# A change to a kernel

A Trainium2 kernel in Tile. Each change is traced through the code before it is run; then its result is given, and at the end why.

## The inputs

From the reference program:

~~~python
D_MODEL = 2048
BATCH = 1
SEQ = 256
DEPTH = 1
MEM_LEN = 256
EPS = 1e-6
DN_HEADS = 8
DN_DK = 128
DN_DV = 128
DN_CONV = 4
DN_CHUNK = 64
SWA_HEADS = 8
SWA_KV_HEADS = 2
SWA_DH = 64
WINDOW = 128
SB_HEADS = 4
SB_DH = 128
SB_BLOCK = 128
X_HEADS = 4
X_DH = 128
D_FF = 4096
FFN_CONV = 3
N_BRANCH = 3
DN_QK_WIDTH = DN_HEADS * DN_DK
DN_WIDTH = DN_HEADS * DN_DV
SWA_WIDTH = SWA_HEADS * SWA_DH
SWA_KV_WIDTH = SWA_KV_HEADS * SWA_DH
SB_WIDTH = SB_HEADS * SB_DH
X_WIDTH = X_HEADS * X_DH
IN_SIZES = (2 * DN_QK_WIDTH + DN_WIDTH, DN_WIDTH, DN_HEADS, DN_HEADS, SWA_WIDTH, 2 * SWA_KV_WIDTH, 3 * SB_WIDTH, N_BRANCH * D_MODEL)
IN_COLS = sum(IN_SIZES)
N_MIXERS = 3
N_HEADS = 16
HEAD_DIM = D_MODEL // N_HEADS
D_FF_2 = 4 * D_MODEL
CONV_WIDTH = 31
MOBA_BLOCK = 256
MOBA_TOPK = 3
MOBA_Q_CHUNK = 16
FOX_Q_BLOCK = 128
NORM_EPS = 1e-6
NEG_INF = -1e30
LAYER_MIXERS = tuple(i % N_MIXERS for i in range(DEPTH))
N_CONV = LAYER_MIXERS.count(0)
N_MOBA = LAYER_MIXERS.count(1)
def setup_inputs(seed=0):
    out = dict(first_inputs(seed))
    for name, value in second_inputs(seed + 1).items():
        if name != "x":
            out[name + "_2"] = value
    return out
def setup_inputs(seed=0):
    import zlib
    import numpy as np
    out = dict(_drawn_inputs(seed))
    spreads = {}
    factors = {'norm_mix': 3.388,
     'dn_norm': 8.0,
     'swa_sinks': 29.897,
     'norm_xattn': 8.0,
     'norm_mem': 8.0,
     'norm_ffn': 3.843,
     'norm1_g_2': 4.765,
     'norm2_g_2': 3.184,
     'conv_b_in_2': 4.668,
     'conv_ln_g_2': 4.112,
     'conv_ln_b_2': 4.734,
     'conv_b_out_2': 3.021,
     'conv_dw_b_2': 7.448}
    for name, (base, spread) in spreads.items():
        noise = np.random.default_rng([zlib.crc32(name.encode()), seed]).standard_normal(out[name].shape)
        drawn = base * np.exp(spread * noise) if base else spread * noise
        out[name] = jnp.asarray(drawn.astype(out[name].dtype))
    for name, factor in factors.items():
        out[name] = (out[name] * factor).astype(out[name].dtype)
    return out
~~~

## The kernel

This version passes the check below. Parts that the changes do not touch are left out, as marked.

~~~python
import math
from contextlib import ExitStack
import numpy as np
import concourse.bass as bass
import concourse.tile as tile
from concourse import mybir
F32 = mybir.dt.float32
F32R = mybir.dt.float32r
AF = mybir.ActivationFunctionType
ALU = mybir.AluOpType
AX = mybir.AxisListType
PSUM = bass.MemoryType.PSUM
D = 2048
T = 256
EPS = 1e-6
SWA_ORDER = [0, 4, 1, 5, 2, 6, 3, 7]
PAR = {}
_at = 0
for _n, _c in [
    ("nxat", 16), ("nmem", 16), ("nffn", 16), ("nfin", 16), ("dnconv", 96), ("dnnorm", 1),
    ("ffnconv", 192), ("n1", 16), ("n2", 16), ("b_in", 32), ("dww", 496), ("dwb", 16), ("lng", 16),
    ("lnb", 16), ("bout", 16), ("modb", 96), ("c", 16), ("alog", 8), ("dtb", 8), ("sinks", 8),
# ... lines 23 to 25 left out
NPAR = _at
CST = {}
# ... lines 28 to 31 left out
NCST = _at
# ... lines 33 to 40 left out
def shape_constants():
    a = np.zeros((128, NCST), np.float32)
    b = np.zeros((128, NCS1), np.float32)
    def put(arr, table, name, val):
        o, c = table[name]
        arr[:, o : o + c] = np.asarray(val, np.float32).reshape(128, c)
# ... lines 47 to 54 left out
    put(a, CST, "fold", np.tile(np.eye(32), (4, 1)))
# ... lines 56 to 59 left out
    for l in range(5):
        s = 1 << l
        lvl[:, l] = (r // (2 * s) == c // (2 * s)) & ((r // s) % 2 == 0) & ((c // s) % 2 == 1)
    put(b, CS1, "lvl", lvl)
    put(b, CS1, "causal", (c >= r) * 128.0 ** -0.5)
    big = 1e30
    q = p[:, None]
    d0 = q - p[None, :]
    put(b, CS1, "dist0", np.where(d0 >= 0, d0, big))
    d1 = q + 128 - np.arange(256)[None, :]
    put(b, CS1, "dist1", np.where((d1 >= 0) & (d1 < 128), d1, big))
    diag = np.where(p[:, None] < p[None, :], 0.0, -big)
    put(b, CS1, "negm", np.concatenate([diag, np.zeros((128, 128)), diag], 1))
    put(b, CS1, "rtri", p[:, None] >= p[None, :])
    return a, b
def build(tc, I, out, dbg=None, stop=None):
    nc = tc.nc
    V, A, G, PE, SY = nc.vector, nc.scalar, nc.gpsimd, nc.tensor, nc.sync
    MUL, ADD, SUB, MAX, MIN = ALU.mult, ALU.add, ALU.subtract, ALU.max, ALU.min
    dbg = dbg or {}
    root = ExitStack()
    def open_pool(name, bufs=1, space=None, stack=root, reuse=True):
        kw = dict(name=name, bufs=bufs)
        if space is not None:
            kw["space"] = space
        elif reuse:
            kw["reuse_waits"] = "tile"
        return stack.enter_context(tc.tile_pool(**kw))
    def dump(name, ap):
        if name in dbg:
            SY.dma_start(dbg[name], ap)
    def f(ap):
        return ap.bitcast(F32)
    def bc(ap, n):
        return ap.unsqueeze(1).to_broadcast([ap.shape[0], n, ap.shape[1]])
    def bcl(ap, n):
        return ap.unsqueeze(2).to_broadcast([ap.shape[0], ap.shape[1], n])
    cp = open_pool("cp")
    ring = open_pool("ring")
    pp = open_pool("pp", space=PSUM)
    sm1 = ExitStack()
    pmain = open_pool("pmain", space=PSUM, stack=sm1)
    par = cp.tile([128, NPAR], F32, name="par")
    cst = cp.tile([128, NCST], F32, name="cst")
    def P(name, i=0, n=1):
        o = PAR[name][0] + i
        return par[:, o : o + n]
    def C0(name):
        o, c = CST[name]
        return cst[:, o : o + c]
    ident, ones = C0("ident"), C0("ones")
    ones_r = cp.tile([128, 128], F32R, name="ones_r")
    K_EPS, K_LNS, K_LNH = (C0("k")[:, i : i + 1] for i in range(3))
    XA = cp.tile([128, 2, 16, 258], F32R, name="XA")
    H = cp.tile([128, 16, 256], F32, name="H")
    def rstd_tile(name):
        return cp.tile([128, 256], F32, name=name, tag="rstd", bufs=2)
    def side(name, shape=(128, 512)):
        return pp.tile(list(shape), F32, name=name, tag="side", bufs=3)
    def main(name):
        return pmain.tile([128, 2, 256], F32, name=name, tag="main", bufs=3)
    def att(name):
        return pmain.tile([128, 512], F32, name=name, tag="att", bufs=2)
    class Stream:
        def __init__(self):
            self.n, self.early, self.then = 0, {}, {}
        def ahead(self, ap):
            self.early[self.key(ap)] = self.sub(ap)
        def key(self, ap):
            return ap.tensor.name, ap.offset
        def sub(self, ap):
            if self.key(ap) in self.early:
                return self.early.pop(self.key(ap))
            i = self.n
            self.n += 1
            raw = ring.tile([128, 4, 256], F32, name=f"raw{i}", tag="raw", bufs=RAW)
            self.load = SY.dma_start(raw.rearrange("p a b -> p (a b)"), ap)
            hi = ring.tile([128, 4, 256], F32R, name=f"whi{i}", tag="whi", bufs=HI)
            lo = ring.tile([128, 4, 256], F32R, name=f"wlo{i}", tag="wlo", bufs=LO)
            A.copy(hi, raw)
            V.tensor_tensor(lo, raw, f(hi), op=SUB)
            self.then.pop(i, lambda: None)()
            return hi, lo
    RAW, HI, LO = 4, 3, 3
    W = Stream()
    def unit(ps, w, subs, X, kt0=0, n=256, wide=True):
        one = ps.shape[2] <= 256
        if wide and not one:
            for si, s in enumerate(subs):
                hi, lo = W.sub(w[s])
                for q in range(4):
                    kt = kt0 + si * 4 + q
                    both = X(slice(0, 2), kt)[:, :, :256]
                    for j in range(2):
                        wh, wl = hi[:, q, j * 128 : j * 128 + 128], lo[:, q, j * 128 : j * 128 + 128]
                        PE.matmul(ps[:, j].rearrange("p (a b) -> p a b", a=2), wh, both, start=si == 0 and q == 0, stop=False)
                        PE.matmul(ps[:, j, :256], wl, both[:, 0], start=False, stop=si == len(subs) - 1 and q == 3)
            U = W.spare(f"wide{W.n}")
            A.copy(U, ps[:, :, 256:])
            V.tensor_tensor(ps[:, :, :256], ps[:, :, :256], U, op=ADD)
            return
        for si, s in enumerate(subs):
            hi, lo = W.sub(w[s])
            for q in range(4):
                kt = kt0 + si * 4 + q
                st = si == 0 and q == 0
                sp = si == len(subs) - 1 and q == 3
                xh, xl = X(0, kt)[:, :n], X(1, kt)[:, :n]
                for j in range(2):
                    wh, wl = hi[:, q, j * 128 : j * 128 + 128], lo[:, q, j * 128 : j * 128 + 128]
                    PE.matmul(ps[:, j, :n], wh, xh, start=st and not (one and j), stop=False)
                    PE.matmul(ps[:, j, :n], wh, xl, start=False, stop=False)
                    PE.matmul(ps[:, j, :n], wl, xh, start=False, stop=sp and (j == 1 or not one))
    def unit_tok(ps, w, subs, X):
        for si, s in enumerate(subs):
            hi, lo = W.sub(w[s])
            for q in range(4):
                kt = si * 4 + q
                st, sp = kt == 0, kt == len(subs) * 4 - 1
                for t in range(2):
                    xh, xl = (X(i, kt)[:, t * 128 : t * 128 + 128] for i in range(2))
                    PE.matmul(ps[:, t, :256], xh, hi[:, q], start=st and t == 0, stop=False)
                    PE.matmul(ps[:, t, :256], xh, lo[:, q], start=False, stop=False)
                    PE.matmul(ps[:, t, :256], xl, hi[:, q], start=False, stop=sp and t == 1)
    def of(t):
        return lambda i, kt: t[:, i, kt, :]
    def split_scaled(dst, kt, src, g):
        A.activation(dst[:, 0, kt, :256], src, AF.Copy, scale=g)
        V.scalar_tensor_tensor(dst[:, 1, kt, :256], src, g, f(dst[:, 0, kt, :256]), op0=MUL, op1=SUB)
    class Stats:
        def __init__(self, pool, name, tag="sacc", sqtag="ssq", engine=None, bufs=2):
            self.pool, self.name, self.n, self.sqtag, self.engine = pool, name, 0, sqtag, engine
            self.bufs = bufs
            self.acc = pool.tile([128, 2, 256], F32, name=name + "_acc", tag=tag, bufs=1)
        def add(self, src, scale=None):
            if self.n == 0:
                sq = self.acc
            else:
                sq = self.pool.tile([128, 2, 256], F32, name=f"{self.name}_sq{self.n}", tag=self.sqtag, bufs=self.bufs)
            if self.engine is not None:
                self.engine.tensor_tensor(sq, src, src, op=MUL)
            elif scale is None:
                A.activation(sq, src, AF.Square)
            else:
                for j in range(2):
                    A.activation(sq[:, j], src[:, j], AF.Square, scale=scale[j])
            if self.n:
                G.tensor_tensor(self.acc, self.acc, sq, op=ADD)
            self.n += 1
        def total(self):
            ps = side(self.name + "_ps")
            hi = self.pool.tile([128, 2, 256], F32R, name=self.name + "_hi", tag=self.sqtag, bufs=self.bufs)
            lo = self.pool.tile([128, 2, 256], F32R, name=self.name + "_lo", tag=self.sqtag, bufs=self.bufs)
            A.copy(hi, self.acc)
            V.tensor_tensor(lo, self.acc, f(hi), op=SUB)
            for i in range(4):
                PE.matmul(ps[:, :256], ones_r, (hi, lo)[i // 2][:, i % 2], start=i == 0, stop=i == 3)
            return ps[:, :256]
        def token_columns(self, dst):
            ps = side(self.name + "_pc")
            for t in range(2):
                for j in range(2):
                    PE.matmul(ps[:, t : t + 1], self.acc[:, j, t * 128 : t * 128 + 128], ones[:, :1], start=j == 0, stop=j == 1)
            self.rsqrt(dst, ps[:, :2], 1.0 / D)
        def rsqrt(self, dst, src, scale):
            A.activation(dst, src, AF.Ln, bias=K_EPS, scale=scale)
            A.activation(dst, dst, AF.Exp, scale=-0.5)
        def rstd(self, dst):
            self.rsqrt(dst, self.total(), 1.0 / D)
            return dst
    s1 = ExitStack()
    p1 = open_pool("p1", stack=s1)
    p1b = open_pool("p1b", stack=s1)
    cs1 = p1b.tile([128, NCS1], F32, name="cs1")
    nmix = p1.tile([128, 16], F32, name="nmix")
    def C1(name):
        o, c = CS1[name]
        return cs1[:, o : o + c]
    A.preload_act_table_set("natural_log_exp_and_others")
    wi = I["w_in"]
    stx = Stats(p1, "stx", "X", "sil", G, 3)
    SY.dma_start(nmix, I["nmix"])
    rx = rstd_tile("rx")
    rxt = p1.tile([128, 2], F32, name="rxt")
    def load_x(i):
        hb = H[:, 2 * i : 2 * i + 2, :]
        SY.dma_start(hb, I["xT"][:, 2 * i : 2 * i + 2, :])
        for kt in (2 * i, 2 * i + 1):
            split_scaled(XA, kt, H[:, kt, :], nmix[:, kt : kt + 1])
    def rest():
        load_x(7)
        W.ahead(wi[17][0])
        with tc.issue_after(W.load.ins):
            SY.dma_start(cst, I["cst"])
            A.copy(ones_r, ones)
            SY.dma_start(par, I["par"])
        for i in range(8):
            stx.add(H[:, 2 * i : 2 * i + 2, :])
        stx.rstd(rx)
        stx.token_columns(rxt)
    for i in range(7):
        load_x(i)
        if i % 2 and i < 6:
            W.ahead(wi[16][i // 2])
    W.then[3] = rest
    XAf = of(XA)
    Y = H
    def scaled(dst, ps, r):
        V.tensor_tensor(dst, ps[:, :, :256], bc(r, 2), op=MUL)
    def log_exp_next():
        tc.keep_in_program_order(A.preload_act_table_set("natural_log_exp_and_others"))
    def sigmoid_into(dst, x):
        A.activation(dst, x, AF.Exp, scale=-1.0)
        V.tensor_scalar(dst, dst, 3e38, None, op0=MIN)
        A.activation(dst, dst, AF.Ln, bias=1.0)
        A.activation(dst, dst, AF.Exp, scale=-1.0)
    def silu_into(dst, x, y, name):
        e = p1.tile([128, 2, 256], F32, name=name + "_e", tag="sil", bufs=3)
        sigmoid_into(e, x)
        V.tensor_tensor(dst, x, e, op=MUL)
    def dn_unit(u, blocks, dst, name):
        ps = main(name)
        unit(ps, wi[u], range(4), XAf)
        U = p1.tile([128, 2, 259], F32, name=name + "_u", tag="cu", bufs=2)
        G.memset(U[:, :, 0:3], 0.0)
        scaled(U[:, :, 3:259], ps, rx)
        acc = p1.tile([128, 2, 256], F32, name=name + "_a", tag="ca", bufs=2)
        more = p1.tile([128, 2, 256], F32, name=name + "_m", tag="sil", bufs=3)
        for j, b in enumerate(blocks):
            A.activation(acc[:, j], U[:, j, 0:256], AF.Copy, scale=P("dnconv", b * 4))
            A.activation(more[:, j], U[:, j, 1:257], AF.Copy, scale=P("dnconv", b * 4 + 1))
        G.tensor_tensor(acc, acc, more, op=ADD)
        for j, b in enumerate(blocks):
            for w in range(2, 4):
                V.scalar_tensor_tensor(acc[:, j], U[:, j, w : w + 256], P("dnconv", b * 4 + w), acc[:, j], op0=MUL, op1=ADD)
        silu_into(dst, acc, None, name)
    def column_sums(ps, src, hi, lo):
        A.copy(hi, src)
        G.tensor_tensor(lo, src, f(hi), op=SUB)
        PE.matmul(ps, ones_r, hi, start=True, stop=False)
        PE.matmul(ps, ones_r, lo, start=False, stop=True)
    def unit_length(q, name):
        flat = q.rearrange("p w c -> p (w c)")
        sq = p1.tile([128, 512], F32, name=name + "_s", tag="sil", bufs=3)
        hi = p1.tile([128, 512], F32R, name=name + "_h", tag="sil", bufs=3)
        lo = p1.tile([128, 512], F32R, name=name + "_l", tag="ca", bufs=2)
        G.tensor_tensor(sq, flat, flat, op=MUL)
        ps = side(name)
        column_sums(ps, sq, hi, lo)
        rs = p1.tile([128, 512], F32, name=name + "_r", tag="sil", bufs=3)
        A.activation(rs, ps, AF.Ln, bias=K_EPS)
        A.activation(rs, rs, AF.Exp, scale=-0.5)
        V.tensor_tensor(flat, flat, rs, op=MUL)
    def dn_project(gr, fill=iter(())):
        qk = p1.tile([128, 4, 2, 256], F32, name=f"qk{gr}", tag="qk", bufs=2)
        v = p1.tile([128, 4, 256], F32, name=f"v{gr}", tag="v", bufs=2)
# ... lines 316 to 327 left out
    def dn_core(gr, qk, v):
        n_ = f"g{gr}"
        hs = slice(4 * gr, 4 * gr + 4)
        def tmp(name, shape, tag, bufs=1, dtype=F32):
            return p1.tile(list(shape), dtype, name=name + n_, tag=tag, bufs=bufs)
        GB = []
# ... lines 334 to 344 left out
        E = tmp("E", (128, 2, 4, 128), "E")
        ET = tmp("ET", (128, 2, 4, 128), "ET")
        V.tensor_scalar(E, D1, 0.0, None, op0=MAX)
        V.tensor_scalar(ET, D1, 0.0, None, op0=MIN)
# ... lines 349 to 383 left out
        X = tmp("X", (128, 8, 128), "X")
        VV = tmp("VV", (128, 8, 128), "VV")
# ... lines 386 to 418 left out
            def tiles(name):
                return [side(f"{name}{c}{o.start}{n_}")[o].rearrange("p (m c) -> p m c", m=512 // c)[:, :8] for o in ups]
# ... lines 421 to 425 left out
            for o, pr in zip(ups, tiles("py")):
# ... lines 427 to 437 left out
        ps = side("wt" + n_)
# ... lines 439 to 442 left out
        S = tmp("S", (128, 4, 128), "kbg")
        for t in range(2):
# ... lines 445 to 448 left out
            for h in range(4):
                PE.matmul(pr[:, h], VV[:, t * 4 + h], vb[:, t, h], start=True, stop=t == 0)
                if t:
                    PE.matmul(pr[:, h], qk[:, h, 1, cs], S[:, h], start=False, stop=True)
            V.tensor_copy(vn, pr)
            ps = side(f"po{t}{n_}")
            po = ps.rearrange("p (h i) -> p h i", h=4)
            for h in range(4):
                if t:
                    PE.matmul(po[:, h], S[:, h], qk[:, h, 0, cs], start=True, stop=False)
                PE.matmul(po[:, h], vn[:, h], ET8[:, t * 4 + h], start=t == 0, stop=True)
            A.copy(v[:, :, cs], po)
# ... lines 461 to 467 left out
    def dn_finish(gr, v):
        n_ = f"f{gr}"
        hs = slice(4 * gr, 4 * gr + 4)
        def tmp(name, shape, tag, dtype=F32):
            return p1.tile(list(shape), dtype, name=name + n_, tag=tag)
        rs = tmp("ors", (128, 4, 256), "t4")
        sq = tmp("osq", (128, 4, 256), "kbg")
        hi = tmp("osqh", (128, 4, 256), "kdec", F32R)
        lo = tmp("osql", (128, 4, 256), "vb", F32R)
        G.tensor_tensor(sq, v, v, op=MUL)
        for i in range(2):
            ps = side(f"on{i}{n_}")
            column_sums(ps, *(x[:, 2 * i : 2 * i + 2].rearrange("p a b -> p (a b)") for x in (sq, hi, lo)))
            r2 = rs[:, 2 * i : 2 * i + 2].rearrange("p a b -> p (a b)")
            A.activation(r2, ps, AF.Ln, bias=K_EPS, scale=1.0 / 128)
# ... lines 483 to 485 left out
    def z_units():
        for i in range(4):
            ps = main(f"z{i}")
            unit(ps, wi[12 + i], range(4), XAf)
            U = p1.tile([128, 2, 256], F32, name=f"z{i}_u", tag="ca", bufs=2)
            scaled(U, ps, rx)
            silu_into(Y[:, 2 * i : 2 * i + 2], U, None, f"z{i}")
    sixw = p1b.tile([128, 6, 256], F32, name="swa6", tag="six", bufs=2)
    for i in range(3):
        ps = main(f"swa{i}")
        unit(ps, wi[16 + i], range(4), XAf)
        if i == 1:
# ... lines 498 to 503 left out
    def swa_attention():
        six = sixw
        vtok = p1b.tile([128, 2, 128], F32, name="swavt")
        ps = att("swavtp")
# ... lines 508 to 510 left out
        for t in range(2):
            nk = 128 * (t + 1)
            dist = C1(f"dist{t}")
            for u in range(2):
                n_ = f"{t}{u}"
                pu = slice(64 * u, 64 * u + 64)
                s = p1b.tile([128, 4, 256], F32, name="s" + n_, tag="sw", bufs=3)
# ... lines 518 to 525 left out
                mx = p1b.tile([128, 4, 4], F32, name="mx" + n_, tag="mx", bufs=2)
# ... lines 527 to 538 left out
                pT = p1b.tile([128, 2, 4, 128], F32, name="pT" + n_, tag="sw", bufs=3)
# ... lines 540 to 550 left out
    def sb_units(hh):
        six = p1b.tile([128, 6, 256], F32, name=f"sb6{hh}", tag="six", bufs=2)
        for i in range(2):
            ps = main(f"sbqk{hh}{i}")
            unit(ps, wi[19 + 2 * hh + i], range(4), XAf)
            scaled(six[:, 2 * i : 2 * i + 2], ps, rx)
        ps = main(f"sbv{hh}")
        unit_tok(ps, wi[23 + hh], range(4), XAf)
        for t in range(2):
            A.activation(six[:, 4 + t], ps[:, t, :256], AF.Copy, scale=rxt[:, t : t + 1])
        return six
    def sb_attention(hh):
        six = sb_units(hh)
        for i in range(2):
# ... lines 565 to 569 left out
            zt = p1b.tile([128, 2, 384], F32, name="zt" + n_, tag="sw", bufs=3)
# ... lines 571 to 577 left out
            ps = att("sr" + n_)
            PE.matmul(ps[:, 0:384], C1("rtri"), e, start=True, stop=False)
            PE.matmul(ps[:, 128:256], ones, e[:, 256:384], start=False, stop=True)
            V.tensor_tensor(zm, zm, ps[:, :384], op=SUB)
            A.activation(zm, zm, AF.Exp)
            yield
            ps = att("so" + n_)
            PE.matmul(ps[:, 0:256], six[:, 4, i * 128 : i * 128 + 128], zm[:, 0:256], start=True, stop=False)
            PE.matmul(ps[:, 128:256], six[:, 5, i * 128 : i * 128 + 128], zm[:, 256:384], start=False, stop=True)
            A.copy(Y[:, 12 + 2 * hh + i], ps[:, :256])
            yield
    def weave(*chains):
        chains = list(chains)
        while chains:
            chains = [c for c in chains if next(c, c) is not c]
    def chain(*parts):
        for p in parts:
            yield from p
    pab = main("pab")
    for si in range(2):
        hi, lo = (w.rearrange("p a b -> p (a b)").rearrange("p (k m) -> p k m", m=128) for w in W.sub(I["w_ab"][si]))
        for q in range(8):
            kt = si * 8 + q
            xh, xl = XA[:, 0, kt, :256], XA[:, 1, kt, :256]
            PE.matmul(pab[:, 0], hi[:, q], xh, start=kt == 0, stop=False)
            PE.matmul(pab[:, 0], hi[:, q], xl, start=False, stop=False)
            PE.matmul(pab[:, 0], lo[:, q], xh, start=False, stop=kt == 15)
    abT = p1.tile([16, 256], F32, name="abT", tag="D1")
    V.tensor_tensor(abT, pab[:16, 0], rx[:16], op=MUL)
# ... lines 607 to 609 left out
    ab = p1.tile([128, 2, 16], F32, name="ab")
    V.tensor_copy(ab.rearrange("p a b -> p (a b)"), pat[:, :32])
    sm = p1.tile([128, 10, 16], F32, name="sm")
    def S16(i):
        return sm[:, i].rearrange("p (t h) -> p t h", t=2)
    g_, be, gc, egc, kdc, bec = (S16(i) for i in range(6))
    t0, t1 = S16(6), S16(7)
    V.tensor_tensor(t0, ab[:, :, 0:8], bc(P("dtb", 0, 8), 2), op=ADD)
    V.scalar_tensor_tensor(t1, t0, -1.0, t0, op0=MUL, op1=MIN)
    A.activation(t1, t1, AF.Exp)
    A.activation(t1, t1, AF.Ln, bias=1.0)
    V.scalar_tensor_tensor(t0, t0, 0.0, t1, op0=MAX, op1=ADD)
    ea = p1.tile([128, 8], F32, name="ea")
    A.activation(ea, P("alog", 0, 8), AF.Exp)
    V.scalar_tensor_tensor(g_, t0, -1.0, bc(ea, 2), op0=MUL, op1=MUL)
    A.activation(be, ab[:, :, 8:16], AF.Exp, scale=-1.0)
    V.tensor_scalar(be, be, 1.0, None, op0=ADD)
    V.reciprocal(be, be)
    pg = side("pg")
    gflat = sm[:, 0]
    PE.matmul(pg[:, 0:16], C1("tri"), gflat, start=True, stop=True)
    PE.matmul(pg[:, 16:32], ones, gflat, start=True, stop=True)
    V.tensor_copy(sm[:, 2], pg[:, 0:16])
    A.activation(sm[:, 3], sm[:, 2], AF.Exp)
    V.tensor_tensor(sm[:, 4], pg[:, 16:32], sm[:, 2], op=SUB)
    A.activation(sm[:, 4], sm[:, 4], AF.Exp)
    V.tensor_tensor(sm[:, 5], sm[:, 1], sm[:, 3], op=MUL)
    dump("gc", gc)
    dump("be", be)
    qk0, v0 = dn_project(0, swa_attention())
    core0 = dn_core(0, qk0, v0)
    for _ in range(3):
        next(core0, None)
    qk1, v1 = dn_project(1, core0)
    weave(core0)
    weave(dn_core(1, qk1, v1), chain(*(sb_attention(hh) for hh in range(2))))
    z_units()
    dn_finish(0, v0)
    dn_finish(1, v1)
    dump("Y", Y)
    s1.close()
    if stop == "mix":
        sm1.close()
        root.close()
        return
    late = open_pool("late")
    def operand(name):
        stack = ExitStack()
        return open_pool(name, stack=stack).tile([128, 2, 16, 256], F32R, name=name), stack
    XC, sC = operand("XC")
    XB, sB = operand("XB")
    XBf, XCf = of(XB), of(XC)
    mod = late.tile([128, 96], F32, name="mod")
    cs = late.tile([128, 16], F32, name="cs")
    def ev(name):
        return late.tile([128, 2, 256], F32, name=name, tag="ev", bufs=7)
    W.spare = ev
    def gemv():
        sigmoid_into(cs, P("c", 0, 16))
        V.tensor_tensor(cs, cs, P("c", 0, 16), op=MUL)
        for gi in range(12):
            acc = [late.tile([128, 1024], F32, name=f"macc{gi}_{i}", tag=f"macc{i}") for i in range(2)]
            for kt in range(16):
                raw = late.tile([128, 1024], F32, name=f"mw{gi}_{kt}", tag="mw", bufs=3)
                SY.dma_start(raw, I["mod_w"][kt * 128 : kt * 128 + 128, gi * 1024 : gi * 1024 + 1024])
                ck = cs[:, kt : kt + 1]
                if kt == 0:
                    V.tensor_scalar(acc[0], raw, ck, None, op0=MUL)
                elif kt == 1:
                    A.activation(acc[1], raw, AF.Copy, scale=ck)
                elif kt % 2 == 0:
                    V.scalar_tensor_tensor(acc[0], raw, ck, acc[0], op0=MUL, op1=ADD)
                else:
                    A.activation(raw, raw, AF.Copy, scale=ck)
                    G.tensor_tensor(acc[1], acc[1], raw, op=ADD)
                if kt < 15:
                    yield
            G.tensor_tensor(acc[0], acc[0], acc[1], op=ADD)
            V.transpose(acc[1], acc[0])
            part = late.tile([128, 32], F32, name=f"mpart{gi}", tag="mpart", bufs=2)
            V.tensor_reduce(part, acc[1].rearrange("p (a b) -> p a b", b=32), axis=AX.X, op=ADD)
            ps = side(f"mod{gi}")
            for b in range(4):
                PE.matmul(ps[32 * b : 32 * b + 32, :8], C0("fold"), part[:, b : 32 : 4], start=True, stop=True)
            V.tensor_tensor(mod[:, gi * 8 : gi * 8 + 8], ps[:, :8], P("modb", gi * 8, 8), op=ADD)
            yield
    modulation = gemv()
    def tick(n):
        for _ in range(n):
            next(modulation, None)
    def split_plain(dst, src, scale=None):
        A.activation(dst(0), src, AF.Copy, scale=1.0 if scale is None else scale)
        if scale is None:
            V.tensor_tensor(dst(1), src, f(dst(0)), op=SUB)
        else:
            V.scalar_tensor_tensor(dst(1), src, scale, f(dst(0)), op0=MUL, op1=SUB)
    def blocks(t, lo, hi):
        return lambda i: t[:, i, lo:hi, :256]
    for i in range(4):
        split_plain(blocks(XC, 4 * i, 4 * i + 4), Y[:, 4 * i : 4 * i + 4])
    G.dma_start(H, I["xT"])
    def gates(n):
        th = []
        for i in range(3):
            ps = main(f"gate{n}_{i}")
            unit(ps, wi[25 + 3 * n + i], range(4), XAf)
            U = ev(f"gu{n}_{i}")
            scaled(U, ps, rx)
            if n < NEXP:
                sigmoid_into(U, U)
            else:
                A.activation(U, U, AF.Tanh, scale=0.5)
                if n == 7 and i == 2:
                    log_exp_next()
            th.append(U)
            if n:
                tick(2)
        return th
    NEXP = 2
    ahead = gates(0)
    for n in range(8):
        th = ahead
        if n < 7:
            ahead = gates(n + 1)
        for i, (subs, kt0) in enumerate((((0, 1), 0), ((2,), 8), ((3,), 12))):
            ps = main(f"br{n}_{i}")
            unit(ps, I["w_br"][n], subs, XCf, kt0)
            if n < NEXP:
                V.tensor_tensor(th[i], th[i], ps, op=MUL)
            else:
                V.scalar_tensor_tensor(th[i], th[i], 1.0, ps, op0=ADD, op1=MUL)
        G.tensor_tensor(th[0], th[0], th[1], op=ADD)
        G.tensor_tensor(th[0], th[0], th[2], op=ADD)
        split_plain(blocks(XB, 2 * n, 2 * n + 2), th[0], None if n < NEXP else 0.5)
        tick(2)
    def residual(ps, n, gains, gi, stats):
        hb = H[:, 2 * n : 2 * n + 2, :]
        V.tensor_tensor(hb, hb, ps[:, :, :256], op=ADD)
        for j in range(2):
            kt = 2 * n + j
            split_scaled(XA, kt, H[:, kt, :], gains[:, gi + kt : gi + kt + 1])
        stats.add(hb)
    st1 = Stats(late, "st1")
    for n in range(8):
        ps = main(f"wo{n}")
        unit(ps, I["w_o"][n], range(4), XBf)
        residual(ps, n, par, PAR["nxat"][0], st1)
        tick(2)
    dump("h1", H)
    if stop == "wo":
        sB.close()
        sC.close()
        sm1.close()
        root.close()
        return
    stm = Stats(late, "stm", "sacc2")
    for i in range(8):
        mt = ev(f"mem{i}")
        G.dma_start(mt, I["memT"][:, 2 * i : 2 * i + 2, :])
        for j in range(2):
            kt = 2 * i + j
            split_scaled(XC, kt, mt[:, j], P("nmem", kt))
        stm.add(mt)
    sB.close()
    sx = ExitStack()
    px = open_pool("px", stack=sx)
    rm = px.tile([128, 256], F32, name="rm")
    rmt = px.tile([128, 2], F32, name="rmt")
    stm.rstd(rm)
    stm.token_columns(rmt)
    r1 = st1.rstd(rstd_tile("r1"))
    kT = px.tile([128, 4, 256], F32, name="xkT")
    xv = px.tile([128, 2, 512], F32, name="xv")
    xq = px.tile([128, 4, 256], F32, name="xq")
    xy = px.tile([128, 2, 4, 256], F32R, name="xy")
    for i in range(2):
        ps = main(f"xk{i}")
        unit(ps, I["w_xkv"][i], range(4), XCf)
        scaled(kT[:, 2 * i : 2 * i + 2], ps, rm)
    for i in range(2):
        ps = main(f"xq{i}")
        unit(ps, I["w_xq"][i], range(4), XAf)
        V.scalar_tensor_tensor(xq[:, 2 * i : 2 * i + 2], ps[:, :, :256], 128.0 ** -0.5, bc(r1, 2), op0=MUL, op1=MUL)
    pts = []
    for t in range(2):
        p = px.tile([128, 4, 256], F32, name=f"xp{t}", tag="xp", bufs=2)
        mx = px.tile([128, 2, 4], F32, name=f"xmx{t}", tag="xmx", bufs=2)
        m, den = mx[:, 0], mx[:, 1]
        for i in range(2):
            ps = side(f"xs{t}{i}")
            pr = ps.rearrange("p (h i) -> p h i", h=2)
            for j in range(2):
                PE.matmul(pr[:, j], xq[:, 2 * i + j, t * 128 : t * 128 + 128], kT[:, 2 * i + j], start=True, stop=True)
            m2 = m[:, 2 * i : 2 * i + 2]
            V.tensor_reduce(m2, pr, axis=AX.X, op=MAX)
            V.tensor_scalar(m2, m2, -1.0, None, op0=MUL)
            for j in range(2):
                h = 2 * i + j
                A.activation(p[:, h], pr[:, j], AF.Exp, bias=m[:, h : h + 1], accum_out=den[:, h : h + 1])
        V.reciprocal(den, den)
        V.tensor_tensor(p, p, bcl(den, 256), op=MUL)
        pts.append(p)
    for i in range(2):
        ps = main(f"xv{i}")
        unit_tok(ps, I["w_xkv"][2 + i], range(4), XCf)
        for t in range(2):
            A.activation(xv[:, t, i * 256 : i * 256 + 256], ps[:, t, :256], AF.Copy, scale=rmt[:, t : t + 1])
    for t in range(2):
        pT = px.tile([128, 2, 4, 128], F32, name=f"xpT{t}", tag="xpT")
        for kb in range(2):
            ps = side(f"xpt{t}{kb}")
            pr = ps.rearrange("p (h i) -> p h i", h=4)
            for h in range(4):
                PE.transpose(pr[:, h], pts[t][:, h, kb * 128 : kb * 128 + 128], ident)
            V.tensor_copy(pT[:, kb], pr)
        ps = side(f"xo{t}")
        pr = ps.rearrange("p (h i) -> p h i", h=4)
        for h in range(4):
            for kb in range(2):
                PE.matmul(pr[:, h], xv[:, kb, h * 128 : h * 128 + 128], pT[:, kb, h], start=kb == 0, stop=kb == 1)
        A.copy(xy[:, 0, :, t * 128 : t * 128 + 128], pr)
        V.tensor_tensor(xy[:, 1, :, t * 128 : t * 128 + 128], pr, f(xy[:, 0, :, t * 128 : t * 128 + 128]), op=SUB)
    st2 = Stats(late, "st2")
    for n in range(8):
        ps = main(f"wxo{n}")
        unit(ps, I["w_xo"][n], [0], of(xy))
        residual(ps, n, par, PAR["nffn"][0], st2)
    sx.close()
    dump("h2", H)
    if stop == "xo":
        sC.close()
        sm1.close()
        root.close()
        return
    sm1.close()
    pmain2 = open_pool("pmain2", space=PSUM)
    def main(name):
        return pmain2.tile([128, 2, 512], F32, name=name, tag="main", bufs=2)
    XB, sB = operand("XB2")
    sf = ExitStack()
    pf = open_pool("pf", stack=sf)
    r2 = st2.rstd(rstd_tile("r2"))
    def hid(i, kt):
        return XB[:, i, kt, :] if kt < 16 else XC[:, i, kt - 16, :]
    for n in range(32):
        ps = main(f"up{n}")
        unit(ps, I["w_up"][n], range(4), XAf)
        U = pf.tile([128, 2, 258], F32, name=f"fu{n}", tag="fu", bufs=2)
        G.memset(U[:, :, 0:2], 0.0)
        scaled(U[:, :, 2:258], ps, r2)
        acc = ev(f"fa{n}")
        for j in range(2):
            w = 3 * (32 * j + n)
            A.activation(acc[:, j], U[:, j, 0:256], AF.Copy, scale=P("ffnconv", w))
            for k in range(1, 3):
                V.scalar_tensor_tensor(acc[:, j], U[:, j, k : k + 256], P("ffnconv", w + k), acc[:, j], op0=MUL, op1=ADD)
        A.activation(acc[:, 0], acc[:, 0], AF.Silu)
        if n == 31:
            log_exp_next()
        V.tensor_tensor(acc[:, 0], acc[:, 0], acc[:, 1], op=MUL)
        split_plain(lambda i: hid(i, n), acc[:, 0])
        tick(2)
    sf.close()
    ge = late.tile([128, 4, 16], F32, name="ge")
    g1e, g2e, og, bo = (ge[:, i] for i in range(4))
    V.tensor_tensor(g1e, P("nfin", 0, 16), P("n1", 0, 16), op=MUL)
    V.scalar_tensor_tensor(g1e, mod[:, 16:32], 1.0, g1e, op0=ADD, op1=MUL)
    st3 = Stats(late, "st3")
    st4 = Stats(late, "st4", "sacc2")
    for n in range(8):
        ps = main(f"dn{n}")
        unit(ps, I["w_down"][n], range(8), hid)
        residual(ps, n, g1e, 0, st3)
        st4.add(H[:, 2 * n : 2 * n + 2, :], [P("nfin", 2 * n + j) for j in range(2)])
        tick(8)
    sB.close()
    sC.close()
    dump("h3", H)
    dump("mod", mod)
    if stop == "ffn":
        root.close()
        return
    def put_shift(sh):
        A.copy(XA[:, 0, :, 256], sh)
        V.tensor_tensor(XA[:, 1, :, 256], sh, f(XA[:, 0, :, 256]), op=SUB)
    G.memset(f(XA[:, :, :, 257]), 0.0)
    put_shift(mod[:, 0:16])
    XB, sB = operand("XB3")
    XBf = of(XB)
    sv = ExitStack()
    pv = open_pool("pv", stack=sv)
    VO = pv.tile([128, 16, 2, 129], F32, name="VO")
    G.memset(VO[:, :, :, 128], 1.0)
    def half(ap):
        return ap.rearrange("p (t c) -> p t c", t=2)
    rr = None
    def vt(name, tag, n=2, bufs=2):
        return pv.tile([128, n, 256], F32, name=name, tag=tag, bufs=bufs)
    r3 = rstd_tile("r3")
    ra = pv.tile([128, 256], F32, name="ra")
    la = pv.tile([128, 4, 256], F32, name="la")
    npiv, piv, sd, nmr = (la[:, i] for i in range(4))
    LNP = 4
    st3.rstd(r3)
    t4 = st4.total()
    V.tensor_tensor(ra, r3, r3, op=MUL)
    V.scalar_tensor_tensor(ra, t4, 1.0 / D, ra, op0=MUL, op1=MUL)
    A.activation(ra, ra, AF.Ln, bias=K_EPS)
    A.activation(ra, ra, AF.Exp, scale=-0.5)
    V.tensor_tensor(ra, ra, r3, op=MUL)
    pln, gram = side("pln")[:, :256], side("gram")[:, :258].rearrange("p (t c) -> p t c", t=2)
    for n in range(16):
        ps = main(f"ci{n}")
        unit(ps, I["cw_in"][n], range(4), XAf, n=258, wide=False)
        bcol = pv.tile([128, 2], F32, name=f"cb{n}", tag="cb", bufs=2)
        o = PAR["b_in"][0] + n
        V.tensor_tensor(bcol, ps[:, :, 256], par[:, o : o + 17 : 16], op=ADD)
        U = vt(f"cu{n}", "cu")
        scaled(U, ps, ra)
        A.activation(U[:, 1], U[:, 1], AF.Sigmoid, bias=bcol[:, 1:2])
        if n == 15:
            log_exp_next()
        Q = pv.tile([128, 286], F32, name=f"cq{n}", tag="cq", bufs=2)
        G.memset(Q[:, 0:30], 0.0)
        V.scalar_tensor_tensor(Q[:, 30:286], U[:, 0], bcol[:, 0:1], U[:, 1], op0=ADD, op1=MUL)
        o, w = VO[:, n, :, :128], PAR["dww"][0] + 31 * n
        NP, NE = (16, 1) if n < 13 else ((14, 4), (9, 9), (6, 14))[n - 13]
        pa = vt(f"pa{n}", "pa", 1)[:, 0]
        A.activation(pa, Q[:, 0:256], AF.Identity, scale=par[:, w : w + 1], bias=P("dwb", n))
        for k in range(1, NP):
            pt = vt(f"pt{n}_{k}", "pt", 1, 3)[:, 0]
            A.activation(pt, Q[:, k : k + 256], AF.Copy, scale=par[:, w + k : w + k + 1])
            G.tensor_tensor(pa, pa, pt, op=ADD)
        if NE:
            pe = side(f"pe{n}")[:, :256]
            for k in range(31 - NE, 31):
                dg = pv.tile([128, 128], F32, name=f"dg{n}_{k}", tag="dg", bufs=8)
                A.activation(dg, ident, AF.Copy, scale=par[:, w + k : w + k + 1])
                PE.matmul(pe, dg, Q[:, k : k + 256], start=k == 31 - NE, stop=k == 30)
        for k in range(NP, 31 - NE):
            qk, wk = half(Q[:, k : k + 256]), par[:, w + k : w + k + 1]
            if k > NP:
                V.scalar_tensor_tensor(o, qk, wk, o, op0=MUL, op1=ADD)
            elif n < LNP:
                V.tensor_scalar(o, qk, wk, None, op0=MUL)
            else:
                V.scalar_tensor_tensor(o, qk, wk, half(npiv), op0=MUL, op1=ADD)
        if NE:
            V.tensor_tensor(pa, pa, pe, op=ADD)
        (V if NE else G).tensor_tensor(o, o, half(pa), op=ADD)
        todo = [n]
        if n < LNP:
# ... lines 962 to 966 left out
        for b in todo:
# ... lines 968 to 970 left out
            for t in range(2):
                PE.matmul(gram[:, t], o[:, t], VO[:, b, t], start=b == 0 and t == 0, stop=b == 15 and t == 1)
    ps = side("lnsum")
    with tc.manual_schedule(engines={mybir.EngineType.DVE, mybir.EngineType.Activation, mybir.EngineType.Pool}):
        V.tensor_tensor(half(la[:, 0]), bc(ident, 2), bcl(gram[:, :, 128], 128), op=MUL)
        V.tensor_tensor(half(la[:, 1]), gram[:, :, :128], bc(ident, 2), op=MUL)
        PE.matmul(ps[:, 0:256], ones, la[:, 0], start=True, stop=False)
        PE.matmul(ps[:, 256:512], ones, la[:, 1], start=False, stop=True)
        V.tensor_scalar(nmr, ps[:, 0:256], -1.0 / D, None, op0=MUL)
        V.tensor_tensor(piv, nmr, nmr, op=MUL)
# ... lines 981 to 984 left out
        V.tensor_tensor(nmr, nmr, sd, op=MUL)
# ... lines 986 to 1002 left out
    before = ln_end
    for n in range(8):
        ps = main(f"co{n}")
        unit(ps, I["cw_out"][n], range(4), XBf, wide=n > 1)
        U = ev(f"cy{n}")
# ... lines 1008 to 1014 left out
        before = V.tensor_tensor(hb, hb, U, op=ADD)
# ... lines 1016 to 1019 left out
        tick(2)
    sv.close()
    dump("h4", H)
    if stop == "conv":
        sB.close()
        root.close()
        return
    XC, sC = operand("XC2")
    sm_ = ExitStack()
    pm = open_pool("pm", stack=sm_)
    r5 = st5.rstd(rstd_tile("r5"))
    for half in range(2):
        for n in range(16):
            ps = main(f"m1_{half}_{n}")
            unit(ps, I["w1"][16 * half + n], range(4), XAf, n=258, wide=False)
            bcol = pm.tile([128, 2], F32, name=f"mb{half}_{n}", tag="mb", bufs=2)
            for j in range(2):
                V.tensor_copy(bcol[:, j : j + 1], ps[:, j, 256:257])
            U = ev(f"mu{half}_{n}")
# ... lines 1039 to 1047 left out
        for n in range(8):
            ps = main(f"m2_{half}_{n}")
            unit(ps, I["w2"][n], range(8 * half, 8 * half + 8), hid, wide=n < 7 or not half)
            for j in range(2):
                kt = 2 * n + j
                V.scalar_tensor_tensor(H[:, kt], ps[:, j, :256], og[:, kt : kt + 1], H[:, kt], op0=MUL, op1=ADD)
            if half:
                SY.dma_start(out[:, 2 * n : 2 * n + 2, :], H[:, 2 * n : 2 * n + 2, :])
    sm_.close()
    sC.close()
    sB.close()
    root.close()
def pack(inp):
    g = {k: np.asarray(v) for k, v in inp.items()}
    def units(w, nsub=None):
        k, n = w.shape
        w = w.reshape(k // 512, 4, 128, n // 256, 256).transpose(3, 0, 2, 1, 4)
        return np.ascontiguousarray(w).reshape(n // 256, k // 512, 128, 1024)
    def fm(v):
        v = v.reshape(v.shape[:-1] + (-1, 128))
        return np.moveaxis(v, (-1, -2), (0, 1))
    w_in = g["w_in"][0]
# ... lines 1070 to 1124 left out
def kernel(**inputs):
    import concourse.bacc as bacc
    from concourse.bass_utils import run_bass_kernel_spmd
    nc = bacc.Bacc("TRN2", target_bir_lowering=False, num_devices=1)
    arrays = pack(inputs)
    I = {k: nc.dram_tensor(k, v.shape, F32, kind="ExternalInput").ap() for k, v in arrays.items()}
    out = nc.dram_tensor("out", (128, 16, 256), F32, kind="ExternalOutput").ap()
    with tile.TileContext(nc, schedule_with_timeline_sim=True) as tc:
        build(tc, I, out)
    r = run_bass_kernel_spmd(nc, [arrays], core_ids=[0])
    got = np.asarray(r.results[0]["out"])
    return np.ascontiguousarray(got.transpose(2, 1, 0).reshape(1, 256, 2048))
~~~

## The check

Each version is built for the chip and then run in the instruction-level simulator with its race detector on. The run must end, and the outputs must be finite and agree with the reference within bounds. A version can fail by a data race, a semaphore race, a deadlock, NaN or inf, wrong values, a read of memory that it has not written, or a refusal by the build. The simulator fills memory that was never written with NaN and refuses most reads of bytes that still belong to an earlier tile. Tile gives a tile its slot at its first write; tiles of one tag take their slots in the order in which the code first writes them, while other ready work may be reordered; a deadlock over slots is found when the kernel is built.

## Change 1, to the kernel above

~~~diff
--- before.py
+++ after.py
@@ -726,6 +726,10 @@
                 tick(2)
         return th
     NEXP = 2
+    sm1.close()
+    pmain2 = open_pool("pmain2", space=PSUM)
+    def main(name):
+        return pmain2.tile([128, 2, 512], F32, name=name, tag="main", bufs=2)
     ahead = gates(0)
     for n in range(8):
         th = ahead
@@ -735,9 +739,9 @@
             ps = main(f"br{n}_{i}")
             unit(ps, I["w_br"][n], subs, XCf, kt0)
             if n < NEXP:
-                V.tensor_tensor(th[i], th[i], ps, op=MUL)
+                V.tensor_tensor(th[i], th[i], ps[:, :, :256], op=MUL)
             else:
-                V.scalar_tensor_tensor(th[i], th[i], 1.0, ps, op0=ADD, op1=MUL)
+                V.scalar_tensor_tensor(th[i], th[i], 1.0, ps[:, :, :256], op0=ADD, op1=MUL)
         G.tensor_tensor(th[0], th[0], th[1], op=ADD)
         G.tensor_tensor(th[0], th[0], th[2], op=ADD)
         split_plain(blocks(XB, 2 * n, 2 * n + 2), th[0], None if n < NEXP else 0.5)
@@ -759,7 +763,6 @@
     if stop == "wo":
         sB.close()
         sC.close()
-        sm1.close()
         root.close()
         return
     stm = Stats(late, "stm", "sacc2")
@@ -838,13 +841,8 @@
     dump("h2", H)
     if stop == "xo":
         sC.close()
-        sm1.close()
         root.close()
         return
-    sm1.close()
-    pmain2 = open_pool("pmain2", space=PSUM)
-    def main(name):
-        return pmain2.tile([128, 2, 512], F32, name=name, tag="main", bufs=2)
     XB, sB = operand("XB2")
     sf = ExitStack()
     pf = open_pool("pf", stack=sf)
~~~

### Trace

1. The hunks in order.
   - After `NEXP = 2`: `sm1.close()` moves up, releasing `pmain` (tags "main" and "att"). `pmain2` opens with "main" as `[128, 2, 512]`, bufs=2.
   - Branch products: `ps` becomes `ps[:, :, :256]` in both arms.
   - Exits `wo` and `xo`: `sm1.close()` goes.
   - Before `XB2`: the old close, pool and `def main` go.

   So gates, br, wo, xk, xq, xv and wxo now use the wide tile.

2. PSUM space. `side` is 3 tiles of 512 fp32, one bank each, so 3 banks. A new main tile is 2×512×4 = 4096 bytes, 2 banks; two make 4. The total is 7 of 8. The new pool may reuse `pmain` banks, whose last users are `z_units` and the attention parts, all earlier in the code. No `att(` call is printed after the close. Space is settled by 3 + 4 = 7.

3. Name `main`. `gates` and the later loops look up `main` in `build` when they run. The first `gates(0)` comes after the new `def main`, and `gemv` takes only `side`. The rebinding closes on `ahead = gates(0)`.

4. Which path does `unit` take? `one = ps.shape[2] <= 256` is now False and `wide=True` by default, so the double-width path runs for gates, br, wo, xk, xq and wxo. `both = X(slice(0, 2), kt)[:, :, :256]` gives `[128,2,256]` from XA (258 wide), XC, XB and xy (256 wide). The output `ps[:, j]` is 512 fp32, exactly one bank. `start=si == 0 and q == 0` is issued for each j, so each bank is opened; the following `wl` matmul adds to columns 0..255. For br, i=1 has subs `(2,)` and kt0=8: kt runs 8..11, with si=0 and q=0 at the first. For wxo, one sub gives kt 0..3. Both are correct.

5. The fold: `A.copy(U, ps[:, :, 256:])`, then V adds U into `ps[:, :, :256]`. V has one PSUM input and one SBUF input, and the output is fp32; both are legal. `W.spare = ev` is assigned before `gates(0)`, so the name exists.

6. Can tag "ev" (bufs=7) deadlock? In trip n=0, gates(0) holds 3 tiles and gates(1) adds 3. Each spare dies after the V add, before the matching `scaled` needs its tile. At the third gate: 3 + 2 + spare = 6, then at most 7. In br: 6 gates plus one spare is 7; the product waits on no further ev tile. Trip n=4 repeats this once trip 3's tiles are freed by `split_plain`, which needs nothing later. In trip n=7 no new gates come. Slots come from a free pool, so 7 suffice. Later, `mem` tiles die after `split_scaled` and `stm.add`. No cycle appears.

7. Does `unit_tok` fit the wide tile? Its remaining user is xv: `ps = main(f"xv{i}")`, `unit_tok(ps, I["w_xkv"][2 + i], range(4), XCf)`. Its lines write `ps[:, t, :256]` with `start=st and t == 0`. Before, t=0 covered bytes 0..1023 and t=1 bytes 1024..2047 of one bank, so the single start cleared both halves' bits. Now `ps[:, 1]` begins at byte 2048: another bank.

8. Following that: at kt=0, t=0, start=True clears the first bank only. At kt=0, t=1, start=False hits the second bank. The Trainium skill's PSUM page says a `first_mm` matmul clears bits only in the bank of its output, and that a matmul without it adds where the bit is set. The bank's previous users in this pool are wide units such as xk and xq, whose j=1 matmuls set bits on all 512 columns; the V fold changes data, not bits. So columns 0..255 of t=1 start from an earlier tile's folded j=1 result. At kt=7 and kt=15 the sums continue on it; no start ever comes for t=1.

9. Effect: `A.activation(xv[:, t, ...], ps[:, t, :256], ...)` for t=1 reads V plus a stale projection. That is memory tokens 128..255 for every head, both i=0 and i=1. The stale values are finite projections of comparable size, so `xo`, `wxo` and H are off. The read itself is of bytes the xv matmuls wrote.

10. Remaining places. `sb_units` also calls `unit_tok`, but runs before the close on the one-bank tile. residual, xk and xq slice `:256`. The exits close `pmain2` through root.

11. Weighing: space, names, slots and the wide path hold. The certain fault is the missing start in the second bank of xv, met on every schedule. Accumulation over finite leftovers is forecast to give wrong values; the lesser possibility is that the accumulate is itself refused as use of an earlier tile's bytes.

Verdict before the run: it gives wrong values (chance of passing: 4 in 100).

### Result

The version read memory that it had not written, or went out of bounds.

~~~text
RuntimeError: Attempt to read data for psum tensor xv0_9467 (id: 243) accessed memory that's potentially conflicting with
  - xq0_9245 (line 732, 
~~~

## Trying a fix

Steps 7 and 8 found it. `xv0_9467` (id 243) is the accumulating tile; `xq0_9245`, with line 732 (the new `return pmain2.tile`), is the earlier owner; the message is cut after it. `unit_tok` must start each bank of a wide tile, while `sb_units` keeps one start.

~~~diff
--- before.py
+++ after.py
@@ -172,4 +172,5 @@
                     PE.matmul(ps[:, j, :n], wl, xh, start=False, stop=sp and (j == 1 or not one))
     def unit_tok(ps, w, subs, X):
+        one = ps.shape[2] <= 256
         for si, s in enumerate(subs):
             hi, lo = W.sub(w[s])
@@ -179,7 +180,7 @@
                 for t in range(2):
                     xh, xl = (X(i, kt)[:, t * 128 : t * 128 + 128] for i in range(2))
-                    PE.matmul(ps[:, t, :256], xh, hi[:, q], start=st and t == 0, stop=False)
+                    PE.matmul(ps[:, t, :256], xh, hi[:, q], start=st and not (one and t), stop=False)
                     PE.matmul(ps[:, t, :256], xh, lo[:, q], start=False, stop=False)
-                    PE.matmul(ps[:, t, :256], xl, hi[:, q], start=False, stop=sp and t == 1)
+                    PE.matmul(ps[:, t, :256], xl, hi[:, q], start=False, stop=sp and (t == 1 or not one))
     def of(t):
         return lambda i, kt: t[:, i, kt, :]
~~~

With a wide tile, the first matmul of each `t` now starts its own bank, so nothing is added to the bytes of `xq0`; each bank also gets its stop. The one-bank tiles of `sb_units` keep their flags. PSUM stays at 7 banks of 8 and no tile is added. The build already got past slot allocation, so the remaining risk is a race or a wrong value after xv, which looks small. Chance of passing: 91 in 100.

The patched version passed the check.

The patched version passed, which confirms that a start for each bank of the wide tile removes the refusal; it was not run on a chip. The patch cures the fault, adds no ordering and keeps the whole of change 1, while `sb_units` keeps its flags. The pass covers all edits together, so the `stop` edit is not proven on its own. The code printed shows no other place to mend.

## Why change 1 failed

The rule is the one on the Trainium skill's PSUM page: `first_mm` clears the bits of its own bank only, and a matmul without it adds where a bit is set. The check's own text supplies the refusal. Before the change, `[128, 2, 256]` put both token halves in one 2 KiB bank, so the single start at t=0 served both.

A chip would be harmed too (not run): xq0's wide matmuls set the bits on all 512 columns of that bank, so tokens 128 to 255 of `xv0` would carry stale sums without an error.

The trace in hindsight. Steps 7 and 8 reached the real cause. The gap is in step 9: "The read itself is of bytes the xv matmuls wrote" holds for the `A.activation` that evacuates the tile, but the step looked at no other read. The accumulating matmul was not counted as a read, although step 8 had just said that it adds to an earlier tile's leftovers.

The check states that the simulator "refuses most reads of bytes that still belong to an earlier tile". Combined with `start=st and t == 0`, that points to a refusal, most likely at the matmul, before any output can be compared. Step 11 held this outcome as "the lesser possibility" and ranked wrong values first. The forecast should have been a refused read of memory that the version had not written.

The count of 3 + 4 = 7 banks in step 2 holds, and the patched version passed with it unchanged.

To carry over. When a PSUM tile is widened so that parts that shared a bank fall into separate banks, check in every helper that takes the tile that each bank's first matmul carries its own start. Where a group's first matmul in a bank has no start, count it as a read of whatever the slot held before, wherever an earlier matmul left the bits set.
